# A change to a kernel

A Trainium2 kernel in raw Bass. Each change is traced through the code before it is run; then its result is given, and at the end why.

## The inputs

From the reference program:

~~~python
D_MODEL = 1024
BATCH = 1
SEQ = 256
DEPTH = 2
CTX_LEN = 256
GRID_W = 64
N_EVEN = (DEPTH + 1) // 2
N_ODD = DEPTH // 2
A_GROUPS = 4
A_GROUP_DIM = 128
A_WIDTH = A_GROUPS * A_GROUP_DIM
A_CHUNK = 128
B_HEADS = 4
B_HEAD_DIM = 128
B_WIDTH = B_HEADS * B_HEAD_DIM
B_CONV = 3
GDN_CHUNK = 64
AB_SPLITS = (A_WIDTH, 2 * A_WIDTH, 2 * A_WIDTH + 3 * B_WIDTH, 2 * A_WIDTH + 4 * B_WIDTH,
             2 * A_WIDTH + 4 * B_WIDTH + 2 * B_HEADS)
AB_IN = 2 * A_WIDTH + 4 * B_WIDTH + 4 * B_HEADS
AB_MIX = A_WIDTH + B_WIDTH
C_HEADS = 8
C_NOPE = 128
C_ROPE = 64
C_VDIM = 128
C_Q_LORA = 384
C_KV_LORA = 256
C_IN = C_Q_LORA + C_KV_LORA + C_ROPE
Q_BLOCK = 128
ROPE_THETA = 10000.0
D_FF = 2816
FFN_CONV = 3
EPS = 1e-6
DEPTH_2 = 1
HEAD_DIM = 64
MIX_WIDTH = D_MODEL
N_HEADS_A = (MIX_WIDTH // 2) // HEAD_DIM
N_HEADS_B = (MIX_WIDTH // 2) // HEAD_DIM
D_NOPE = HEAD_DIM
D_ROPE = HEAD_DIM // 2
KV_RANK = 2 * HEAD_DIM
V_DIM = HEAD_DIM
IDX_HEADS = 8
IDX_DIM = HEAD_DIM
TOPK_MAX = 256
def setup_inputs(seed=0):
    out = dict(first_inputs(seed))
    for name, value in second_inputs(seed + 1).items():
        if name != "x":
            out[name + "_2"] = value
    return out
def setup_inputs(seed=0):
    import zlib
    import numpy as np
    out = dict(_drawn_inputs(seed))
    spreads = {}
    factors = {'a_ln_g': 5.429,
     'a_ln_b': 7.828,
     'b_norm_g': 3.759,
     'mla_q_norm_g': 8.0,
     'mla_kv_norm_g': 4.925,
     'kv_norm_g_2': 8.0,
     'norm_cross_g_2': 8.0,
     'norm_mem_g_2': 8.0,
     'norm_mlp_g_2': 9.67,
     'norm_final_g_2': 7.434}
    for name, (base, spread) in spreads.items():
        noise = np.random.default_rng([zlib.crc32(name.encode()), seed]).standard_normal(out[name].shape)
        drawn = base * np.exp(spread * noise) if base else spread * noise
        out[name] = __import__('jax').numpy.asarray(drawn.astype(out[name].dtype))
    for name, factor in factors.items():
        out[name] = (out[name] * factor).astype(out[name].dtype)
    return out
~~~

## The kernel

This version passes the check below. Parts that the changes do not touch are left out, as marked.

~~~python
import math
from contextlib import ExitStack
import concourse.bass as bass
from concourse import mybir
P = 128
D = 1024
KC = D // P
SEQ = 256
T2 = 2 * SEQ
D_FF = 2816
FC = D_FF // P
D_FF_2 = 4096
HEADS = 4
EPS = 1e-6
NEG = -1e30
TAKEN = -3e38
BLOCK_CHUNKS = 8
BLOCK = BLOCK_CHUNKS * P
# ... lines 19 to 21 left out
COL_AT = {}
_n = 0
for _name, _w in COLS:
    COL_AT[_name] = _n
    _n += _w
NCOLS = _n
# ... lines 28 to 51 left out
NORMS = [("n1_0", 8, T2), ("n2_0", 8, T2), ("n1_1", 8, T2), ("cq", 3, SEQ), ("ckv", 2, T2), ("mem", 8, SEQ), ("n2_1", 8, SEQ), ("mix", 8, SEQ),
         ("final1", 8, SEQ), ("kv2", 1, SEQ), ("cross", 8, SEQ), ("mlp", 8, SEQ), ("final2", 8, SEQ)]
# ... lines 54 to 60 stand in the diff
NORM_C0, NORM_S0 = {}, {}
_c = _s = 0
for _name, _nc, _ in NORMS:
    NORM_C0[_name], NORM_S0[_name] = _c, _s
    NORM_X0[_name] = _c - sum(n for m, n, _ in NORMS[:NORM_I[_name]] if m in UNSCALED)
    _c += _nc
# ... lines 67 to 72 stand in the diff
MOD_IN, MOD_UP = 24, UP_MODS * FC // 2
DN_MODS = [4, 4, 3, 3, 3, 3, 3, 0]
DN_FIRST = [MOD_IN + MOD_UP + sum(DN_MODS[:m]) for m in range(KC)]
# ... lines 76 to 114 left out
def lay_out(a):
# ... lines 116 to 125 left out
    def blocks(w, pad=0):
# ... lines 127 to 134 left out
        return b.reshape(P, n, BLOCK).transpose(1, 0, 2)
    def moving(w):
# ... lines 137 to 142 stand in the diff
    def wide(w):
        return np.concatenate([w, z(w.shape[0], -w.shape[1] % P)], axis=1)
# ... lines 145 to 164 left out
    assert [len(s) for s in stream] == [n for _, n, _ in STAGES]
# ... lines 166 to 168 left out
    cols = [np.stack([vec(a["c_ctx"]), vec(a["c"][0])], axis=2).reshape(P, -1),
# ... lines 170 to 176 left out
            vec(a["norm_mem_g_2"][0]), vec(a["norm_mlp_g_2"][0]), vec(a["norm_final_g_2"]), np.full((P, 1), EPS, f), np.ones((P, 1), f)]
    gdn, late = tables()
# ... lines 179 to 185 stand in the diff
        "cols": np.ascontiguousarray(np.concatenate(cols, axis=1)),
        "gdn_tables": gdn, "late_tables": late, "ident": np.eye(P, dtype=f),
# ... lines 188 to 193 left out
DONE_BLOCK, DONE_TILE = {}, {}
def count_signals():
    n = 0
    for name, nb, nt in STAGES:
        b, t = B0[name], T0[name]
        if name in ("uq", "ukv_k"):
            per = 3 if name == "uq" else 2
# ... lines 201 to 223 left out
def two_blocks_kernel(nc, x_in, mem_in, a_head, a_stream, cond_rows, w_stream, cols, gdn_tables, late_tables, ident, ws_t, bs_row, ln_rows, w_uk, w_uv, out):
    F32, F32R = mybir.dt.float32, mybir.dt.float32r
    ALU, ACT, AXES = mybir.AluOpType, mybir.ActivationFunctionType, mybir.AxisListType
    ds = bass.ds
    ctx = ExitStack()
    with ctx:
        base = -(-nc.sbuf_base // 64) * 64
        end = nc.sbuf_usable_end // 32 * 32
        cursor = [base]
        def place(name, shape, dt=F32):
            size = 4
            for s in shape[1:]:
                size *= s
            size = -(-size // 32) * 32
            t = nc.alloc_sbuf_tensor_at(name, shape, dt, offset=cursor[0])
            cursor[0] += size
            assert cursor[0] <= end, (name, cursor[0] - end)
            return t
# ... lines 242 to 246 left out
        X = place("x", [P, KC, T2])
        C = place("cols_sb", [P, NCOLS])
        MOD = place("mod", [P, 2, 6, KC, 2])
        GM = place("gains", [P, 2, 2, KC, 2])
        ID = place("ident_sb", [P, P])
        ONES = place("ones", [P, P])
        STD = place("std", [P, T2])
        SM = place("small", [P, 72])
        XP = place("conv_in", [P, 2, 2, SEQ + 2])
        tmp_at = cursor[0]
        TMP = place("tmp", [P, KC, T2])
        after_tmp = cursor[0]
# ... lines 259 to 268 stand in the diff
        A32 = place("act", [P, T2])
        cursor[0] = after_tmp
        SQN = place("squares_n1_1", [P, KC, T2])
        cursor[0] = tmp_at + 4 * T2 * 4
        CB1 = place("cond_rows1", [P, 2, D])
        cursor[0] = tmp_at
# ... lines 275 to 278 left out
        cursor[0] = tmp_at
# ... lines 280 to 286 left out
        cursor[0] = decay_at
        VN = place("v_new", [P, 2, HEADS, P])
        SD = place("state_decayed", [P, 2, HEADS, P])
        cursor[0] = decay_at
        ONQ = place("out_squares", [P, HEADS, SEQ])
        cursor[0] = decay_at
# ... lines 293 to 298 stand in the diff
        GTOK = place("g_tok", [P, 4, 40])
        GC = place("g_cum", [P, 4, 2, 8])
# ... lines 301 to 306 left out
        inverse_at = cursor[0]
        WT = place("w_t", [P, 4, HEADS, P])
# ... lines 309 to 314 stand in the diff
        TU = place("inv_u", [P, 4, HEADS, P])
        squares_at = cursor[0]
        ATT = place("attn_t", [P, 4, HEADS, P])
        QG0 = place("qg0", [P, 2, HEADS, P])
        S = place("state", [P, 2, HEADS, P])
        AT = place("a_halves", [P, 4, HEADS, 64])
        AX = place("a_cross", [P, 2, HEADS, 64])
        cursor[0] = squares_at
        SQK = place("k_squares", [P, 4, T2])
        cursor[0] = after_tmp
# ... lines 325 to 328 left out
        cursor[0] = zone
# ... lines 330 to 332 left out
        cursor[0] = zone
# ... lines 334 to 345 left out
        cursor[0] = late
        AH1 = place("act_high1", [P, FC, SEQ], F32R)
        AL1 = place("act_low1", [P, FC, SEQ], F32R)
        cursor[0] = late
# ... lines 350 to 354 left out
        IX = place("index", [P, 2, SEQ])
        RL = place("relu", [P, 2, SEQ])
        AM = place("top_mask", [P, 2, SEQ])
        WE = place("w_eff", [P, 2, 8])
# ... lines 359 to 365 left out
        cursor[0] = late
        QC = place("cross_q", [P, 8, SEQ])
        cursor[0] = late
# ... lines 369 to 371 left out
        cursor[0] = a_ring_at
        WH2 = place("w_high2", [P, 2, BLOCK], F32R)
        cursor[0] = late_end
        WL2 = place("w_low2", [P, 2, BLOCK], F32R)
        cursor[0] = tmp_at
# ... lines 377 to 383 left out
        def slot_before(n):
            late_block = n - B0["in1"]
            return n - 2 if late_block < 2 else B0["in1"] - 1 if late_block < 4 else n - 4
# ... lines 387 to 400 stand in the diff
        def bank(i, a, b):
            return BK[i][:, 0:a * b].rearrange("p (a b) -> p a b", a=a)
# ... lines 403 to 408 left out
        def sem(name):
            return ctx.enter_context(nc.semaphore(name))
# ... lines 411 to 425 stand in the diff
        names = ("l2_sq l2_ss l2_log g_fac g_rows g_in g_soft g_tr g_tok g_cs g_cum g_exp gb_r gb_d gb_e gb_at gb_ax gb_q gb_k "
                 "gv_t gv_vb gv_k u_zero lv_ct lv_m lv_m1 lv_x lv_tu lv_tc uw_ready u_out w_out on_sq on_ss on_root on_std on_bc on_n on_y on_hi y_b "
                 "vt_t vt_out ln_mean ln_sq ln_std ln_r ln_n ln_g ln_v sp_s sp_b sp_y sp_hi y_a").split()
        G = {n: sem(n) for n in names}
        sc_w, sc_v, sc_s, sc_state, sc_o, sc_out, sc_sd = ([sem(f"{n}{d}") for d in range(2)] for n in (
# ... lines 431 to 433 left out
        A = {n: sem(n) for n in names}
# ... lines 435 to 475 left out
        def q_decayed(st, q):
            tl, d = q // 2, q % 2
            at = st * SEQ + tl * P
            return QG0[:, tl, :, :] if d == 0 else QKV[:, 0:HEADS, at:at + P]
        GATES, UV_AT, GATE_AT = 12, 13, 21
# ... lines 481 to 503 left out
        def first_pair(st, k):
            if st == 0 or k % 2:
# ... lines 506 to 511 stand in the diff
        block = ctx.enter_context(nc.Block())
        @block.tensor
        def _(pe):
            mm = nc.tensor.matmul
            def mm3(out_, wh, wl, xh, xl, first, last):
                mm(out_, wh, xh, start=first, stop=False)
                mm(out_, wh, xl, start=False, stop=False)
                return mm(out_, wl, xh, start=False, stop=last)
# ... lines 520 to 526 stand in the diff
                for k in range(KC):
                    w = slice(k * P, (k + 1) * P)
                    last = mm3(PL[t % 2][:, 0:width], wh(n)[:, w], wl(n)[:, w], HH[:, k, x], HL[:, k, x], k == 0, k == KC - 1)
                last.then_inc(pe_done, 1)
            def first_tiles(name, x, width, ready, order=None):
                n, t = B0[name], T0[name]
                behind = 3 if lead(name) == 2 else 2
                order = order or [(j, k) for step in range(KC + behind) for j, k in ((0, step), (1, step - behind)) if 0 <= k < KC]
                for j, k in order:
                    if k == 0:
                        weights(n + j)
                        free_bank(t + j)
                    if j == 0:
                        pe.wait_ge(*ready(k))
                    w = slice(k * P, (k + 1) * P)
                    last = mm3(PL[(t + j) % 2][:, 0:width], wh(n + j)[:, w], wl(n + j)[:, w], HH[:, k, x], HL[:, k, x], k == 0, k == KC - 1)
                    if k == KC - 1:
                        last.then_inc(pe_done, 1)
            def h_ready(name):
                return lambda k: (n_lo, NORM_S0[name] + k + 1)
            def norm_sum(name, c=0, count=1):
                _, nch, width = NORMS[NORM_I[name]]
                chunks = [0, *range(EARLY, nch)] if name in SUMMED else range(nch)
                for k in chunks:
                    if name in SUMMED and k == 0:
                        pe.wait_ge(n_early, (EARLY - 1) * (SUMMED.index("final1" if name == "mix" else name) + 1))
                    else:
                        pe.wait_ge(n_sq, sq_count(name, k))
                    for t in range(width // P):
                        last = mm(SUMS[t][:, c:c + 1], squares(name, k)[:, t * P:(t + 1) * P], ONES[:, 0:1], start=(k == 0), stop=(k == nch - 1))
                if count:
                    last.then_inc(n_ss, count)
            def norm_spread(name):
                pe.wait_ge(n_std, NORM_I[name] + 1)
                for t in range(NORMS[NORM_I[name]][2] // P):
                    last = mm(BK[0][:, t * P:(t + 1) * P], STD[:, 8 + t:9 + t].to_broadcast([P, P]), ID[:], start=True, stop=True)
                last.then_inc(n_bc, 1)
# ... lines 564 to 594 stand in the diff
                tl, d, z = q // 2, q % 2, 4 * st + q
# ... lines 596 to 918 left out
            def moving(name, xh, xl, x0, some, toks, per_tile):
                for b in some:
                    n = B0[name] + b
                    weights(n)
                    first, final = b % per_tile == 0, b % per_tile == per_tile - 1
                    for tok in range(toks):
                        t = T0[name] + (b // per_tile) * toks + tok
                        if first:
                            free_bank(t)
                        for kk in range(2):
                            k = 2 * (b % per_tile) + kk
                            x = slice(x0 + tok * P, x0 + (tok + 1) * P)
                            w = slice(kk * 512, (kk + 1) * 512)
                            o = PL[t % 2][:]
                            mm(o, xh[:, k, x], wh(n)[:, w], start=(first and kk == 0), stop=False)
                            mm(o, xh[:, k, x], wl(n)[:, w], start=False, stop=False)
                            last = mm(o, xl[:, k, x], wh(n)[:, w], start=False, stop=(final and kk == 1))
                        last.then_inc(pe_done, 1)
# ... lines 937 to 1098 left out
            def dsa_values(h, qt, pt, nk):
                at = h // 4 * SEQ + qt * P
# ... lines 1101 to 1150 left out
            def down2(i):
                for m in range(2):
                    t = T0["dn2"] + m
                    free_bank(t, 2 * i)
                    for k in range(32):
# ... lines 1156 to 1161 left out
                        if k % 8 == 7:
                            last.then_inc(pe_done, 1)
# ... lines 1164 to 1167 left out
        def _(sp):
            def load_w(n, off=0):
                sp.dma_start(RAW[:, n % 4, :], w_stream[n + off]).then_inc(w_landed[n % 4], 16)
            def next_w(s, off=0):
                sp.wait_ge(w_low, s + 1 + off)
                load_w(s + 4, off)
            def load_a(j, off=0):
# ... lines 1175 to 1208 stand in the diff
            with sp.Fori(0, 3) as i:
                for s in range(4):
                    next_w(B0["out0"] + s, 4 * i)
# ... lines 1212 to 1232 left out
            for k in range(0, KC, 4):
                sp.wait_ge(n_xn, NORM_X0["final2"] + k + 4)
                sp.dma_start(out[:, k:k + 4, :], X[:, k:k + 4, LAT]).then_inc(out_done, 16)
            sp.wait_ge(out_done, 32)
# ... lines 1237 to 1243 stand in the diff
            nc.gpsimd.memset(PROD0[:, 1:2], 0.0).then_inc(m_acc, 1)
            def sum_early(*names):
                for k in range(1, EARLY):
                    for j, name in enumerate(names):
                        before = (EARLY - 1) * SUMMED.index(names[0])
                        pool.wait_ge(n_sq, sq_count(name, k))
# ... lines 1250 to 1257 stand in the diff
                tl, z = q // 2, 4 * st + q
                tok = slice(st * SEQ + tl * P, st * SEQ + (tl + 1) * P)
# ... lines 1260 to 1266 left out
            for st in range(2):
# ... lines 1268 to 1295 left out
                if st == 0:
                    for t in range(4):
# ... lines 1298 to 1300 left out
                        nc.gpsimd.tensor_tensor(x, x, LNR[:, 1, :, :], ALU.add).then_inc(G["ln_v"], 1)
            for d in range(2):
                pool.wait_ge(sc_s[d], 3)
            for t in range(4):
                tok = slice(t * P, (t + 1) * P)
                pool.wait_ge(G["sp_hi"], t + 1)
# ... lines 1307 to 1313 stand in the diff
            pool.wait_ge(n_xn, NORM_X0["n1_1"] + 8)
            pool.dma_start(X[:, :, CTX], mem_in).then_inc(mem_ready, 16)
            sum_early("n2_1")
            sum_early("mix", "final1")
            pool.wait_ge(tile_out, T0["dn1"] + KC + 2)
# ... lines 1319 to 1350 left out
        def streams(name):
            return [(CTX, 0), (LAT, 1)] if NORMS[NORM_I[name]][2] == T2 else [(CTX, 1)]
        @block.scalar
        def _(act):
            f = nc.scalar.activation
            steps = [0]
            def link(ins):
                steps[0] += 1
                ins.then_inc(act_step, 1)
                act.wait_ge(act_step, steps[0])
            def split(n, off=0):
# ... lines 1362 to 1369 stand in the diff
            def norm_start(name):
                i = NORM_I[name]
                f(SM[:, 32 + i:33 + i], col("one"), ACT.Sqrt)
                if NORM_S0[name]:
                    act.wait_ge(n_lo, NORM_S0[name])
                if i:
                    act.wait_ge(n_xn, NORM_X0[name])
# ... lines 1377 to 1387 left out
            def norm_high(name, some=None):
                _, nch, width = NORMS[NORM_I[name]]
                if name not in SPLIT:
                    return
                for k in some or range(nch):
# ... lines 1393 to 1399 stand in the diff
                    else:
                        f(norm_dst(name, k, 0), TMP[:, k, 0:width], ACT.Copy).then_inc(n_hi, 1)
# ... lines 1402 to 1404 left out
            def norm(name, ready):
                norm_start(name)
                for k in range(NORMS[NORM_I[name]][1]):
                    square(name, k, ready(k))
                norm_end(name)
            def chunk_squares(name, k, ready):
                if name == "final1":
                    act.wait_ge(*ready)
                    f(squares("mix", k), norm_src("mix", k), ACT.Square, scale=col("final1", k)).then_inc(n_sq, 1)
                square(name, k, ready)
            def residuals(name, per, then):
                norm_start("mix" if then == "final1" else then)
                for m in range(KC + 1):
                    if m:
                        if then in UNSCALED:
                            act.wait_ge(tile_out, T0[name] + m + 2)
                            f(norm_dst(then, m - 1, 0), X[:, m - 1, LAT], ACT.Identity, scale=col(then, m - 1)).then_inc(n_hi, 1)
# ... lines 1422 to 1426 left out
                    norm_end(then)
            def conv_in(t, k, cv, taps, width, it=0, per=0):
# ... lines 1429 to 1459 stand in the diff
                if t < 8:
# ... lines 1461 to 1463 left out
            def gate_rows():
# ... lines 1465 to 1468 left out
                f(SM[:, 2:3], col("one"), ACT.Copy).then_inc(tile_out, 1)
# ... lines 1470 to 1472 left out
                f(GB[0:8, :], GB[0:8, :], ACT.Ln, bias=C[0:8, COL_AT["one"]:COL_AT["one"] + 1]).then_inc(G["g_in"], 1)
# ... lines 1474 to 1582 left out
            def up(layer, ah, width):
                name = f"up{layer}"
                cv, taps = 12 + 2 * FC * layer, COL_AT["fconv"] + 2 * FC * 3 * layer
# ... lines 1586 to 1590 left out
                def silu(p, i):
                    act.wait_ge(conv_done, cv + 2 * p + 3 + 4 * i)
                    f(SG[:, 0:width], C1[:, 0, 0:width], ACT.Silu).then_inc(silu_done, 1)
                def high(p, i):
                    act.wait_ge(act_done, FC * layer + p + 1 + 2 * i)
                    f(ahf[:, ds(p * width + 2 * width * i, width)], A32[:, 0:width], ACT.Copy).then_inc(act_hi, 1)
                def step(i, first=False):
# ... lines 1598 to 1601 left out
                    more(0, i)
# ... lines 1603 to 1609 stand in the diff
                    taps_of(2, i)
# ... lines 1611 to 1802 left out
        def _(dve):
            v = nc.vector
            steps = [0]
            def link(ins):
                steps[0] += 1
                ins.then_inc(dve_step, 1)
                dve.wait_ge(dve_step, steps[0])
            def low(n, off=0):
                if n >= NBLK:
                    return
                dve.wait_ge(w_high, n + 1 + off)
                v.tensor_tensor(wl(n), RAW[:, n % 4, :], wh(n), ALU.subtract).then_inc(w_low, 1)
            def modulation(first, n, b=None):
                bias = C[:, COL_AT["ada_b"] + first:COL_AT["ada_b"] + first + n].unsqueeze(2).to_broadcast([P, n, 2])
                o = MODF[:, 2 * first:2 * (first + n)].rearrange("p (m s) -> p m s", s=2)
                products = o if b is None else BK[b][:, 0:2 * n].rearrange("p (m s) -> p m s", s=2)
                return v.tensor_tensor(o, products, bias, ALU.add)
            def gains(layer, which):
                at = COL_AT["norm1" if which == 0 else "norm2"] + KC * layer
                g = C[:, at:at + KC].unsqueeze(2).to_broadcast([P, KC, 2])
                return v.scalar_tensor_tensor(GM[:, layer, which, :, :], MOD[:, layer, 3 * which + 1, :, :], 1.0, g, ALU.add, ALU.mult)
            def norm_factor(name):
                i = NORM_I[name]
                nt = NORMS[i][2] // P
                dve.wait_ge(n_root, i + 1)
                v.reciprocal(STD[:, 8:8 + nt], STD[:, 0:nt]).then_inc(n_std, 1)
# ... lines 1829 to 1836 stand in the diff
                    dve.wait_ge(n_hi, NORM_S0[name] + k + 1)
# ... lines 1838 to 1843 left out
                    last.then_inc(n_lo, 1)
                for k in range(nch):
                    src = norm_src(name, k)
                    o = TMP[:, k, 0:width] if name in SPLIT else src
                    if name in MODULATED:
                        for x, s in streams(name):
                            ins = v.scalar_tensor_tensor(o[:, x], src[:, x], GM[:, layer, part // 3, k, s:s + 1], BK[0][:, x], ALU.mult, ALU.mult)
                    else:
                        gain = {"cq": "mla_q", "ckv": "mla_kv"}.get(name, name)
                        ins = v.scalar_tensor_tensor(o, src, col(gain, k), BK[0][:, 0:width], ALU.mult, ALU.mult)
# ... lines 1854 to 1861 left out
                v.tensor_tensor(gain, C[:, COL_AT["final1"]:COL_AT["final1"] + KC], C[:, COL_AT["mix"]:COL_AT["mix"] + KC], ALU.mult)
# ... lines 1863 to 1876 left out
                        v.tensor_tensor(norm_dst("mix", k - 1, 1), TMP[:, k - 1, CTX], norm_dst("mix", k - 1, 0), ALU.subtract).then_inc(n_lo, 1)
            def conv(t, k, cv, taps, width, it=0, per=0):
                n = width // SEQ
                o = C1[:, k % 2, 0:width].rearrange("p (s t) -> p s t", s=n)
                dve.wait_ge(tile_out, t + 3 + per * it)
                v.scalar_tensor_tensor(o, XP[:, k % 2, 0:n, 0:SEQ], C[:, ds(taps + 3 * k + 3 * per * it, 1)], o, ALU.mult, ALU.add).then_inc(conv_mid, 1)
                dve.wait_ge(conv_mid, cv + k + 1 + per * it)
                v.scalar_tensor_tensor(o, XP[:, k % 2, 0:n, 2:SEQ + 2], C[:, ds(taps + 3 * k + 2 + 3 * per * it, 1)], o, ALU.mult, ALU.add).then_inc(conv_done, 1)
            def add(name, m, gate, width, it=0, per=0):
                t = T0[name] + m
                blocks = DONE_TILE[T0[name] + 1] - DONE_TILE[T0[name]]
                dve.wait_ge(pe_done, DONE_TILE[t] + blocks * per * it)
                for x, s in ([(CTX, 0), (LAT, 1)] if width == T2 else [(LAT, 1)]):
                    o = XF[:, ds(m * T2 + x.start + per * T2 * it, SEQ)]
                    y = PL[t % 2][:, x if width == T2 else CTX]
                    if gate is None:
                        last = v.tensor_tensor(o, o, y, ALU.add)
                    else:
# ... lines 1895 to 1922 stand in the diff
                for s, o in enumerate((products[:], w)):
                    if s == 0:
                        dve.wait_ge(m_acc, 2 * j + 1 + 2 * off)
# ... lines 1926 to 1935 stand in the diff
                dve.wait_ge(G["gb_r"], z + 1)
# ... lines 1937 to 1955 left out
            for t in range(GATES, 24):
# ... lines 1957 to 1966 left out
                if t == 14:
                    dve.wait_ge(G["g_in"], 1)
                    link(v.scalar_tensor_tensor(GA[0:8, :], GA[0:8, :], 0.0, GB[0:8, :], ALU.max, ALU.add))
                    v.tensor_scalar(GT[0:8, :], GA[0:8, :], SM[0:8, 4:5], -1.0, ALU.mult, ALU.mult).then_inc(G["g_soft"], 1)
# ... lines 1971 to 1977 stand in the diff
                    by_q, by_k = (LR[:, :, 4 * i:4 * i + 4].unsqueeze(2).to_broadcast([P, 4, 2, HEADS]) for i in range(2))
# ... lines 1979 to 1988 left out
                    v.tensor_tensor(BR, by_k, by_q, ALU.subtract).then_inc(G["g_cum"], 1)
            def last_modulations(k):
                if k == 3:
                    dve.wait_ge(m_acc, 2 + 2 * MOD_IN)
# ... lines 1993 to 2046 left out
            for st in range(2):
# ... lines 2048 to 2089 left out
                for k in range(2):
# ... lines 2091 to 2096 left out
                    for d in range(2 if n < 3 else 0):
                        dve.wait_ge(sc_s[d], n + 1)
                        if n:
                            dve.wait_ge(sc_sd[d], n)
                            ins = v.tensor_tensor(S[:, d, :, :], SD[:, d, :, :], bank(2 + d, 4, P), ALU.add)
                        else:
                            ins = v.tensor_copy(S[:, d, :, :], bank(2 + d, 4, P))
                        ins.then_inc(sc_state[d], 1)
                    for d in range(2):
# ... lines 2106 to 2109 left out
                        ins = v.tensor_copy(o, new) if k == 0 else v.tensor_tensor(o, o, new, ALU.add)
# ... lines 2111 to 2124 left out
            def up(layer, ah, al, width):
                name = f"up{layer}"
                cv, taps = 12 + 2 * FC * layer, COL_AT["fconv"] + 2 * FC * 3 * layer
# ... lines 2128 to 2202 left out
            norm("n2_0")
            up(0, AH0, AL0, T2)
# ... lines 2205 to 2211 stand in the diff
            norm("cq")
# ... lines 2213 to 2217 left out
            def rotate(tiles, r0, some):
                for i in some:
# ... lines 2220 to 2224 left out
                    v.tensor_tensor(x, x, RT[:, i % 2, :], ALU.add).then_inc(A["rp_d"], 1)
# ... lines 2226 to 2284 left out
                    v.scalar_tensor_tensor(x, x, col("final1", k), BK[0][:, LAT], ALU.mult, ALU.mult).then_inc(n_xn, 1)
            def index_sum(b):
                for c in index_at(b):
# ... lines 2288 to 2292 left out
                    if h == 0:
                        ins = v.tensor_scalar(ix, rl, WE[:, qt, h:h + 1], None, ALU.mult)
                    else:
                        ins = v.scalar_tensor_tensor(ix, rl, WE[:, qt, h:h + 1], ix, ALU.mult, ALU.add)
# ... lines 2297 to 2306 left out
            for j in range(SIDE):
                low((B0["xk"] + j if j < 8 else B0["xv"] + j - 8) + lead("xk"))
                index_sum(4 + j)
                if j == TOP_AT[0]:
                    dve.wait_ge(A["ix_a"], 16)
                    for qt in range(2):
                        ins = v.tensor_tensor(IX[:, qt, 0:(1 + qt) * P], IX[:, qt, 0:(1 + qt) * P], causal[:, qt, 0:(1 + qt) * P], ALU.add)
# ... lines 2314 to 2319 left out
                if j == TOP_AT[-1] + 1:
                    for qt in range(2):
                        ins = v.tensor_scalar(AM[:, qt, 0:(1 + qt) * P], IX[:, qt, 0:(1 + qt) * P], -2e38, NEG, ALU.is_gt, ALU.mult)
# ... lines 2323 to 2400 left out
~~~

## The check

Each version is built for the chip and then run in the instruction-level simulator with its race detector on. The run must end, and the outputs must be finite and agree with the reference within bounds. A version can fail by a data race, a semaphore race, a deadlock, NaN or inf, wrong values, a read of memory that it has not written, or a refusal by the build. The simulator fills memory that was never written with NaN and refuses most reads of bytes that still belong to an earlier tile.

## Change 1, to the kernel above

~~~diff
--- before.py
+++ after.py
@@ -54,7 +54,7 @@
 NORM_I = {n: i for i, (n, _, _) in enumerate(NORMS)}
 SPLIT = {"n1_0", "n2_0", "n1_1", "cq", "ckv", "n2_1", "mix", "cross", "mem", "mlp"}
 MODULATED = {"n1_0": (0, 0), "n2_0": (0, 3), "n1_1": (1, 0), "n2_1": (1, 3)}
-SUMMED = ("n1_0", "n2_0", "n1_1", "n2_1", "mix", "final1", "cross", "mlp", "final2")
+SUMMED = ("n2_0", "n1_1", "n2_1", "mix", "final1", "cross", "mlp", "final2")
 EARLY = KC - 2
 UNSCALED = ("cross", "mlp")
 NORM_X0 = {}
@@ -67,6 +67,9 @@
     _s += _nc if _name in SPLIT else 0
 A_FIRST = 16
 A_COLS = 8
+FRONT = 4
+ROW_RING = 5
+COL_RING = 3
 A_ALL = 96
 STREAMED = A_ALL - A_FIRST
 UP_MODS = 3
@@ -137,6 +140,9 @@
         k, m = w.shape
         b = w.reshape(k // 256, 2, P, m // 512, 512).transpose(3, 0, 2, 1, 4)
         return b.reshape(-1, P, BLOCK)
+    def column_pairs(w):
+        k, m = w.shape
+        return w.reshape(2, 4, P, m // 256, 256).transpose(3, 0, 2, 1, 4).reshape(-1, P, BLOCK)
     def rows_of(w):
         k, m = w.shape
         return w.T.reshape(m // P, P, k)
@@ -179,7 +185,7 @@
     return {
         "x_in": np.concatenate([tr(a["ctx"][0]), tr(a["x"][0])], axis=2),
         "mem_in": tr(a["mem_2"][0]),
-        "a_head": moving(a["ada_w"][0][:, :A_COLS * P]),
+        "a_head": column_pairs(a["ada_w"][0][:, :A_COLS * P]),
         "a_stream": np.concatenate([rows_of(a["ada_w"][0][:, A_COLS * P:]), rows_of(a["ada_w"][1])]),
         "cond_rows": np.tile(np.stack([a["c_ctx"], a["c"][0]])[None], (P, 1, 1)),
         "w_stream": np.concatenate(stream),
@@ -259,10 +265,6 @@
         HH = place("h_high", [P, KC, T2], F32R)
         HL = place("h_low", [P, KC, T2], F32R)
         zone = cursor[0]
-        cursor[0] = after_tmp
-        A16 = place("a_first", [P, A_FIRST, BLOCK])
-        MR = place("mod_rows", [2, 2, 512])
-        CW = place("cond_wide", [P, KC, P])
         cursor[0] = tmp_at
         C1 = place("conv_mid", [P, 2, T2])
         SG = place("silu_g", [P, T2])
@@ -293,6 +295,7 @@
         LNR = place("ln_rows_sb", [P, 2, 4, P])
         cursor[0] = zone
         QKV = place("qkv", [P, 12, T2])
+        uv_at = cursor[0]
         UV = place("uv", [P, 8, T2])
         GATE = place("gate", [P, 4, T2])
         GTAB = place("gdn_tab", [P, NGDN])
@@ -309,6 +312,13 @@
         cursor[0] = inverse_at
         CB0 = place("cond_rows0", [P, 2, D])
         PROD0 = place("mod_products0", [P, D])
+        AROW = place("a_rows", [P, ROW_RING, BLOCK])
+        cursor[0] = uv_at
+        ACOL = place("a_cols", [P, COL_RING, 2, BLOCK])
+        cursor[0] = zone + FRONT * T2 * 4
+        WHF = place("w_high_front", [P, 2, BLOCK], F32R)
+        WLF = place("w_low_front", [P, 2, BLOCK], F32R)
+        assert cursor[0] <= uv_at
         cursor[0] = inverse_at
         TTH = place("inv_t_u", [P, 2, 4, HEADS, 64])
         TT, TH = TTH[:, 0, :, :, :], TTH[:, 1, :, :, :]
@@ -387,14 +397,21 @@
         def lead(name):
             return 2 if B0[name] < B0["in1"] else 3
         def wh(n):
+            if 2 <= n < FRONT:
+                return WHF[:, n - 2, :]
             return WH[:, slot(n), :] if slot(n) < 2 else WH2[:, slot(n) - 2, :]
         def wl(n):
+            if 2 <= n < FRONT:
+                return WLF[:, n - 2, :]
             return WL[:, slot(n), :] if slot(n) < 2 else WL2[:, slot(n) - 2, :]
         PLS = ctx.enter_context(nc.psum_tensor("proj", [P, 2, 512], F32))
         BKS = ctx.enter_context(nc.psum_tensor("bank", [P, 6, 512], F32))
         PL = [PLS[:, i, :] for i in range(2)]
         BK = [BKS[:, i, :] for i in range(6)]
-        MROWS = [BK[1], BK[5]]
+        SHIFTS = (BK[1], BK[5])
+        SC = SM[:, 48:64]
+        def first_bank(t):
+            return BK[t] if 2 <= t < FRONT else PL[t % 2]
         ROWS = [(BK[0], BK[1]), (PL[0], PL[1])]
         SUMS = [BK[i] for i in (0, 2, 3, 4)]
         OUT_BANKS = (PL, BK[0:2])
@@ -411,15 +428,15 @@
         cols_in, x_ready, gdn_in, ws_in, late_in, uk_in, mem_ready, out_done = map(
             sem, ("cols_in", "x_ready", "gdn_in", "ws_in", "late_in", "uk_in", "mem_ready", "out_done"))
         dn_scaled = sem("dn_scaled")
-        a_first = [sem(f"a_first{i}") for i in range(4)]
-        a_rows = [sem(f"a_rows{i}") for i in range(4)]
+        a_cols = [sem(f"a_cols{i}") for i in range(COL_RING)]
+        a_rows = [sem(f"a_rows{i}") for i in range(ROW_RING)]
+        cond_spread, shifted, mod_front = map(sem, ("cond_spread", "shifted", "mod_front"))
         m_front = sem("m_front")
         w_landed = [sem(f"w_landed{i}") for i in range(4)]
         a_landed = [sem(f"a_landed{i}") for i in range(2)]
-        w_high, w_low, pe_done, tile_out, a_used = map(sem, ("w_high_ready", "w_low_ready", "pe_done", "tile_out", "a_used"))
-        cond_ready, mod_ready, init, m_sum, m_rows, m_acc = map(
-            sem, ("cond_ready", "mod_ready", "init", "m_sum", "m_rows", "m_acc"))
-        rows_in = [sem(f"rows_in{i}") for i in range(2)]
+        w_high, w_low, pe_done, tile_out = map(sem, ("w_high_ready", "w_low_ready", "pe_done", "tile_out"))
+        cond_ready, mod_ready, init, m_acc = map(sem, ("cond_ready", "mod_ready", "init", "m_acc"))
+        rows_in = sem("rows_in")
         n_sq, n_early, n_ss, n_root, n_std, n_bc, n_xn, n_hi, n_lo = map(sem, ("n_sq", "n_early", "n_ss", "n_root", "n_std", "n_bc", "n_xn", "n_hi", "n_lo"))
         conv_mid, conv_done, silu_done, act_done, act_hi, act_lo = map(sem, ("conv_mid", "conv_done", "silu_done", "act_done", "act_hi", "act_lo"))
         dve_step, act_step = sem("dve_step"), sem("act_step")
@@ -506,6 +523,7 @@
                 return pair_of(2 if st else 2 + 2 * (k % 2))
             return PLS[:, :, 0:4 * 64].rearrange("p s (h j) -> p s h j", h=HEADS)
         TURNS = [(3, 8), (16, 20)]
+        IN_MODS = {12: (8, 9), 13: (10, 11), 14: (12,), 15: (13, 14), 16: (15,), 17: (16, 17), 18: (18,), 19: (19, 20), 20: (21,), 21: (22,), 22: (23,)}
         NLEV = 7
         LEVELS = [(lev, q) for lev in range(NLEV) for q in range(4)]
         NSTEP = len(LEVELS)
@@ -520,7 +538,7 @@
             def weights(n, off=0):
                 pe.wait_ge(w_low, n + 1 + off)
             def free_bank(t, off=0):
-                pe.wait_ge(tile_out, t + 1 + off)
+                pe.wait_ge(tile_out, (t - 1 if FRONT <= t < FRONT + 2 else t + 1) + off)
             def tile(n, t, x, width, off=0):
                 weights(n, off)
                 free_bank(t, off)
@@ -564,31 +582,66 @@
             def norm(name):
                 norm_sum(name)
                 norm_spread(name)
+            def front_shift(g, some=(0, 1)):
+                for c in some:
+                    if c == 0:
+                        pe.wait_ge(a_cols[g % COL_RING], 16 * (g // COL_RING + 1))
+                        if g >= 2:
+                            pe.wait_ge(mod_front, g - 1)
+                    for k in range(KC):
+                        at = k % 4 * 256 + c * P
+                        last = mm(SHIFTS[g % 2][:, 2 * c:2 * c + 2], ACOL[:, g % COL_RING, k // 4, at:at + P], SC[:, 2 * k:2 * k + 2], start=(k == 0), stop=(k == KC - 1))
+                    if c == 1:
+                        last.then_inc(shifted, 1)
+            def front(j, *chunks):
+                for k in chunks:
+                    if k == 0:
+                        weights(j)
+                        if j < 2:
+                            free_bank(j)
+                    pe.wait_ge(n_lo, NORM_S0["n1_0"] + k + 1)
+                    w = slice(k * P, (k + 1) * P)
+                    last = mm3(first_bank(j)[:], wh(j)[:, w], wl(j)[:, w], HH[:, k, :], HL[:, k, :], k == 0, k == KC - 1)
+                    if k == KC - 1:
+                        last.then_inc(pe_done, 1)
+            pe.wait_ge(cols_in, 32)
+            pe.wait_ge(cond_ready, 1)
+            for s in range(2):
+                for h in range(2):
+                    for k in range(4):
+                        c = 2 * (4 * h + k) + s
+                        last = mm(BK[1 + 2 * s + h][:, k * P:(k + 1) * P], SC[:, c:c + 1].to_broadcast([P, P]), ID[:], start=True, stop=True)
+                    last.then_inc(cond_spread, 1)
             pe.wait_ge(init, 1)
-            pe.wait_ge(cond_ready, 1)
-            for g in range(2):
-                for k in range(KC):
-                    if k % 4 == 0:
-                        pe.wait_ge(a_first[2 * g + k // 4], 16)
-                    if g == 1 and k == 4:
-                        norm_spread("n1_0")
-                    last = mm(MROWS[g][:], CW[:, k, :], A16[:, 4 * g + k // 2, k % 2 * 512:(k % 2 + 1) * 512], start=(k == 0), stop=(k == KC - 1))
-                last.then_inc(m_sum, 1)
-                if g == 0:
-                    norm_sum("n1_0")
-            pe.wait_ge(cols_in, 32)
-            for m in range(A_COLS):
-                pe.wait_ge(m_rows, m // 4 + 1)
-                nc.tensor.transpose(BK[1][:, 2 * m:2 * m + 2], MR[0:2, m // 4, m % 4 * P:(m % 4 + 1) * P], ID[0:2, 0:2]).then_inc(a_used, 1)
-            first_tiles("in0", slice(0, T2), T2, h_ready("n1_0"))
-            for s in (2, 3):
-                tile(s, s, slice(0, T2), T2)
+            pe.wait_ge(cond_ready, 2)
+            norm_sum("n1_0")
+            front_shift(0, (0,))
+            norm_spread("n1_0")
+            front_shift(0, (1,))
+            front_shift(1)
+            front(0, 0, 1)
+            front(1, 0, 1)
+            front_shift(2)
+            front(0, 2, 3)
+            front(1, 2, 3)
+            front_shift(3)
+            front(2, 0, 1, 2, 3)
+            front(0, 4, 5)
+            front(1, 4, 5)
+            front(2, 4, 5)
+            front(3, 0, 1, 2, 3, 4, 5)
+            front(0, 6)
+            front(1, 6)
+            for j in range(2):
+                front(j, 7)
+            for j in range(2, FRONT):
+                front(j, 6, 7)
             def lengths(j):
                 pe.wait_ge(G["l2_sq"], j + 1)
                 for t in range(4):
                     last = mm(BK[4][:, 8 * t + j:8 * t + j + 1], squared(j)[:, t * P:(t + 1) * P], ONES[:, 0:1], start=True, stop=True)
                 last.then_inc(G["l2_ss"], 1)
-            for t in range(4, GATES):
+            for t in range(FRONT, GATES):
                 tile(t, t, slice(0, T2), T2)
                 lengths(t - 4)
             def rows(st, q):
@@ -1175,34 +1228,46 @@
                 if j >= 2:
                     sp.wait_ge(m_acc, 2 * j + 2 * off)
                 sp.dma_start(AR[:, j % 2, :], a_stream[A_FIRST - A_COLS + j + off]).then_inc(a_landed[j % 2], 16)
-            sp.dma_start(CB0[:], cond_rows).then_inc(rows_in[0], 16)
+            sp.dma_start(C[:], cols).then_inc(cols_in, 16)
+            sp.dma_start(ID[:], ident).then_inc(cols_in, 16)
             sp.dma_start(X[:], x_in).then_inc(x_ready, 16)
             def load_cols(g):
-                m = slice(2 * g, 2 * g + 2)
-                sp.dma_start(A16[:, m, :], a_head[m].rearrange("m p n -> p m n")).then_inc(a_first[g], 16)
-            def load_rows(g):
-                m = slice(2 * g, 2 * g + 2)
-                sp.dma_start(A16[:, A_COLS + 2 * g:A_COLS + 2 * g + 2, :], a_stream[m].rearrange("m p n -> p m n")).then_inc(a_rows[g], 16)
+                if g >= COL_RING:
+                    sp.wait_ge(shifted, g - COL_RING + 1)
+                sp.dma_start(ACOL[:, g % COL_RING, :, :], a_head[2 * g:2 * g + 2].rearrange("m p n -> p m n")).then_inc(a_cols[g % COL_RING], 16)
+            def load_row(m):
+                if m >= ROW_RING:
+                    sp.wait_ge(m_front, 2 * (m - ROW_RING + 1))
+                sp.dma_start(AROW[:, m % ROW_RING, :], a_stream[m]).then_inc(a_rows[m % ROW_RING], 16)
+            load_row(0)
+            load_row(1)
             load_cols(0)
-            load_rows(0)
+            load_row(2)
+            load_w(0)
             load_cols(1)
-            load_rows(1)
-            load_rows(2)
+            load_w(1)
+            load_row(3)
+            load_row(4)
             load_cols(2)
-            load_rows(3)
+            load_w(2)
+            load_row(5)
+            load_row(6)
             load_cols(3)
-            for n in range(4):
-                load_w(n)
+            load_w(3)
+            load_row(7)
             load_a(0)
             load_a(1)
-            with sp.Fori(0, 5) as i:
+            for s in range(FRONT):
+                next_w(s)
+            with sp.Fori(0, 2) as i:
                 for s in range(4):
-                    next_w(s, 4 * i)
+                    next_w(s + FRONT, 4 * i)
                     load_a(s + 2, 4 * i)
-            for s in range(20, 25):
+            for s in range(GATES, 25):
                 next_w(s)
-                if s < 22:
-                    load_a(s + 2)
+                for j in IN_MODS.get(s, ()):
+                    if j + 2 < MOD_IN:
+                        load_a(j + 2)
             up_at = MOD_IN
             load_a(up_at)
             load_a(up_at + 1)
@@ -1237,7 +1302,6 @@
         @block.gpsimd
         def _(pool):
             nc.gpsimd.memset(ONES[:], 1.0).then_inc(init, 1)
-            nc.gpsimd.memset(CW[:], 0.0).then_inc(init, 1)
             for k in range(2):
                 nc.gpsimd.memset(XP[:, k, :, 0:SEQ + 2:SEQ + 1], 0.0).then_inc(conv_done, 1)
             nc.gpsimd.memset(PROD0[:, 0:1], 0.0).then_inc(m_acc, 1)
@@ -1250,8 +1314,7 @@
                         if k > 1:
                             pool.wait_ge(n_early, before + len(names) * (k - 2) + j + 1)
                         nc.gpsimd.tensor_tensor(squares(name, 0), squares(name, 0), squares(name, k), ALU.add).then_inc(n_early, 1)
-            sum_early("n1_0")
-            pool.wait_ge(mod_ready, 1)
+            pool.wait_ge(mod_front, KC // 2)
             pool.dma_start(GTAB[:], gdn_tables).then_inc(gdn_in, 16)
             pool.wait_ge(gdn_in, 16)
             def decayed(st, q):
@@ -1307,7 +1370,7 @@
                 nc.gpsimd.tensor_tensor(HL[:, 0:4, tok], UV[:, 0:4, tok], HH[:, 0:4, tok], ALU.subtract).then_inc(G["y_a"], 1)
             sum_early("n2_0")
             pool.wait_ge(n_lo, NORM_S0["n2_0"] + KC)
-            pool.dma_start(CB1[:], cond_rows).then_inc(rows_in[1], 16)
+            pool.dma_start(CB1[:], cond_rows).then_inc(rows_in, 16)
             sum_early("n1_1")
             pool.wait_ge(tile_out, T0["dn0"] + KC + 2)
             pool.dma_start(LTAB[:], late_tables).then_inc(late_in, 16)
@@ -1362,8 +1425,8 @@
                 if n >= NBLK:
                     return
                 act.wait_ge(w_landed[n % 4], 16 * (n // 4 + 1) + 4 * off)
-                if n >= 2:
-                    act.wait_ge(pe_done, DONE_BLOCK[slot_before(n)] + off)
+                if n >= FRONT:
+                    act.wait_ge(pe_done, DONE_BLOCK[slot_before(n) if n >= FRONT + 2 else n - FRONT] + off)
                 f(wh(n), RAW[:, n % 4, :], ACT.Copy).then_inc(w_high, 1)
             def done(t, off=0):
                 act.wait_ge(pe_done, DONE_TILE[t] + off)
@@ -1393,7 +1456,7 @@
                     act.wait_ge(n_xn, NORM_X0[name] + k + 1)
                     if name in MODULATED:
                         layer, part = MODULATED[name]
-                        act.wait_ge(mod_ready, {"n1_0": 1, "n2_0": 2}.get(name, 3))
+                        act.wait_ge(*((mod_front, k // 2 + 1) if name == "n1_0" else (mod_ready, 1 if name == "n2_0" else 2)))
                         for x, s in streams(name):
                             last = f(norm_dst(name, k, 0)[:, x], TMP[:, k, x], ACT.Identity, bias=MOD[:, layer, part, k, s:s + 1])
                         last.then_inc(n_hi, 1)
@@ -1429,31 +1492,27 @@
                 act.wait_ge(pe_done, DONE_TILE[t] + per * it)
                 act.wait_ge(conv_done, cv + k + 1 + per * it)
                 n = width // SEQ
-                f(XP[:, k % 2, 0:n, 1:SEQ + 1], PL[t % 2][:, 0:width].rearrange("p (s t) -> p s t", s=n), ACT.Copy)
-                f(C1[:, k % 2, 0:width], PL[t % 2][:, 0:width], ACT.Identity, scale=C[:, ds(taps + 3 * k + 1 + 3 * per * it, 1)]).then_inc(tile_out, 1)
-            act.dma_start(C[:], cols).then_inc(cols_in, 16)
-            act.dma_start(ID[:], ident).then_inc(cols_in, 16)
+                f(XP[:, k % 2, 0:n, 1:SEQ + 1], first_bank(t)[:, 0:width].rearrange("p (s t) -> p s t", s=n), ACT.Copy)
+                f(C1[:, k % 2, 0:width], first_bank(t)[:, 0:width], ACT.Identity, scale=C[:, ds(taps + 3 * k + 1 + 3 * per * it, 1)]).then_inc(tile_out, 1)
             act.wait_ge(cols_in, 32)
-            cond = C[:, COL_AT["cond"]:COL_AT["cond"] + 16]
-            act.wait_ge(init, 2)
-            f(CW[:, :, 0:2], cond.rearrange("p (k s) -> p k s", s=2), ACT.Silu).then_inc(cond_ready, 1)
-            act.wait_ge(rows_in[0], 16)
-            f(CB0[:], CB0[:], ACT.Silu).then_inc(cond_ready, 1)
+            f(SC, C[:, COL_AT["cond"]:COL_AT["cond"] + 16], ACT.Silu).then_inc(cond_ready, 1)
             norm_start("n1_0")
             for k in range(KC):
                 square("n1_0", k, (x_ready, 16))
             norm_root("n1_0")
-            for g in range(2):
-                if g == 1:
-                    split(0)
-                    split(1)
-                act.wait_ge(m_sum, g + 1)
-                f(MR[0:2, g, :], MROWS[g][0:2, :], ACT.Copy).then_inc(m_rows, 1)
             for j in range(2):
                 f(SM[:, j:j + 1], col("one"), ACT.Copy).then_inc(tile_out, 1)
-            norm_high("n1_0")
+            split(0)
+            split(1)
+            norm_high("n1_0", (0, 1))
+            split(2)
+            norm_high("n1_0", (2, 3))
+            split(3)
+            norm_high("n1_0", (4, 5))
+            norm_high("n1_0", (6, 7))
             for t in range(GATES):
-                split(t + 2)
+                if t < 2 or t >= FRONT:
+                    split(t + FRONT if t < 2 else t + 2)
                 conv_in(t, t, 0, COL_AT["bconv"], T2)
                 act.wait_ge(conv_done, t + 3)
                 f(QKV[:, t, :], C1[:, t % 2, :], ACT.Silu).then_inc(silu_done, 1)
@@ -1603,7 +1662,7 @@
                     taps_of(1, i)
                     more(1, i)
                     if first and layer == 0:
-                        act.wait_ge(rows_in[1], 16)
+                        act.wait_ge(rows_in, 16)
                         f(CB1[:], CB1[:], ACT.Silu).then_inc(cond_ready, 1)
                     silu(0, i)
                     act.wait_ge(silu_done, 12 + FC * layer + 1 + 2 * i)
@@ -1829,8 +1888,7 @@
             def norm(name):
                 i = NORM_I[name]
                 _, nch, width = NORMS[i]
-                if name != "n1_0":
-                    norm_factor(name)
+                norm_factor(name)
                 dve.wait_ge(n_bc, i if name == "final2" else i + 1)
                 layer, part = MODULATED.get(name, (0, 0))
                 def low_part(k):
@@ -1895,28 +1953,66 @@
                         g = MODF[:, ds((gate * KC + m) * 2 + s + 2 * per * it, 1)]
                         last = v.scalar_tensor_tensor(o, y, g, o, ALU.mult, ALU.add)
                 last.then_inc(tile_out, 1)
-            dve.wait_ge(cond_ready, 2)
-            dve.wait_ge(m_acc, 2)
-            for m in range(A_FIRST - A_COLS):
-                if m % 2 == 0:
-                    dve.wait_ge(a_rows[m // 2], 16)
-                w = A16[:, A_COLS + m, :]
+            def front_sums(m):
+                dve.wait_ge(a_rows[m % ROW_RING], 16 * (m // ROW_RING + 1))
+                w = AROW[:, m % ROW_RING, :]
                 for s, o in enumerate((PROD0[:], w)):
                     if m and s == 0:
                         dve.wait_ge(m_front, 2 * m - 1)
                     v.scalar_tensor_tensor(o, w, 1.0, CB0[:, s, :], ALU.mult, ALU.mult,
                                            accum_out=MODF[:, 2 * (A_COLS + m) + s:2 * (A_COLS + m) + s + 1]).then_inc(m_front, 1)
-                if m == 3:
-                    norm_factor("n1_0")
-            dve.wait_ge(m_front, 2 * (A_FIRST - A_COLS))
-            link(modulation(A_COLS, A_FIRST - A_COLS))
-            gains(0, 0)
+            def front_modulation(g):
+                k = 2 * g
+                dve.wait_ge(m_front, 2 * k + 4)
+                link(modulation(A_COLS + k, 2))
+                at = COL_AT["norm1"] + k
+                v.scalar_tensor_tensor(GM[:, 0, 0, k:k + 2, :], MOD[:, 0, 1, k:k + 2, :], 1.0, C[:, at:at + 2].unsqueeze(2).to_broadcast([P, 2, 2]), ALU.add, ALU.mult)
+                dve.wait_ge(shifted, g + 1)
+                modulation(k, 2, (1, 5)[g % 2]).then_inc(mod_front, 1)
+                dve.wait_ge(mod_front, g + 1)
+            def front_chunks(g):
+                for k in (2 * g, 2 * g + 1):
+                    for x, s in streams("n1_0"):
+                        ins = v.scalar_tensor_tensor(TMP[:, k, x], X[:, k, x], GM[:, 0, 0, k, s:s + 1], BK[0][:, x], ALU.mult, ALU.mult)
+                    ins.then_inc(n_xn, 1)
+                for k in (2 * g, 2 * g + 1):
+                    dve.wait_ge(n_hi, NORM_S0["n1_0"] + k + 1)
+                    for x, s in streams("n1_0"):
+                        last = v.scalar_tensor_tensor(HL[:, k, x], TMP[:, k, x], MOD[:, 0, 0, k, s:s + 1], HH[:, k, x], ALU.add, ALU.subtract)
+                    last.then_inc(n_lo, 1)
+            for s in range(2):
+                for h in range(2):
+                    dve.wait_ge(cond_spread, 2 * s + h + 1)
+                    ins = v.tensor_copy(CB0[:, s, h * 512:(h + 1) * 512], BK[1 + 2 * s + h][:])
+            ins.then_inc(cond_ready, 1)
+            dve.wait_ge(cond_ready, 2)
+            dve.wait_ge(m_acc, 2)
+            front_sums(0)
+            front_sums(1)
+            front_sums(2)
+            norm_factor("n1_0")
             low(0)
+            dve.wait_ge(n_bc, 1)
+            front_modulation(0)
+            front_chunks(0)
             low(1)
-            dve.wait_ge(a_used, A_COLS)
-            modulation(0, A_COLS, 1).then_inc(mod_ready, 1)
-            dve.wait_ge(mod_ready, 1)
-            norm("n1_0")
+            front_sums(3)
+            front_modulation(1)
+            front_chunks(1)
+            front_sums(4)
+            low(2)
+            front_sums(5)
+            front_modulation(2)
+            front_chunks(2)
+            low(3)
+            front_sums(6)
+            front_sums(7)
+            front_modulation(3)
+            front_chunks(3)
+            for t in range(FRONT):
+                if t < 2:
+                    low(t + FRONT)
+                conv(t, t, 0, COL_AT["bconv"], T2)
             def mod_tile(j, cond, products, off=0):
                 dve.wait_ge(a_landed[j % 2], 16 * (j // 2 + 1) + 8 * off)
                 w = AR[:, j % 2, :]
@@ -1926,10 +2022,10 @@
                     v.scalar_tensor_tensor(o, w, 1.0, cond[:, s, :], ALU.mult, ALU.mult,
                                            accum_out=MODF[:, ds(2 * (A_FIRST + j) + s + 2 * off, 1)]).then_inc(m_acc, 1)
             dve.wait_ge(cond_ready, 2)
-            with dve.Fori(0, 3) as i:
+            with dve.Fori(0, 2) as i:
                 for s in range(4):
-                    low(s + 2, 4 * i)
-                    conv(s, s, 0, COL_AT["bconv"], T2, i, 4)
+                    low(s + 6, 4 * i)
+                    conv(s + FRONT, s + FRONT, 0, COL_AT["bconv"], T2, i, 4)
                     mod_tile(s, CB0, PROD0, 4 * i)
             def decays(st, q):
                 tl, d, z = q // 2, q % 2, 4 * st + q
@@ -1971,7 +2067,7 @@
                 if t in ROWS_AT:
                     decays(0, ROWS_AT[t])
                     triangles(0, ROWS_AT[t])
-                for j in ((t,) if t < 19 else (19, 20) if t == 19 else (t + 1,) if t < 23 else ()):
+                for j in IN_MODS.get(t, ()):
                     mod_tile(j, CB0, PROD0)
                 if t == 16:
                     cum, total = GC[:, :, :, 0:4], GC[:, :, :, 4:8]
@@ -2205,7 +2301,7 @@
             dve.wait_ge(m_acc, 2 + 2 * (MOD_IN + MOD_UP))
             link(modulation(A_FIRST + MOD_IN, MOD_UP))
             down(0, T2)
-            dve.wait_ge(mod_ready, 3)
+            dve.wait_ge(mod_ready, 2)
             norm("n1_1")
             low(B0["in1"] + 2)
             rest("in1", 0, 4)
~~~

### Trace

1. Hunks in order.
- `SUMMED` drops `n1_0`; new `FRONT`=4, `ROW_RING`=5, `COL_RING`=3; `column_pairs` relays `a_head`.
- `A16`, `MR`, `CW` go. `AROW` (20 KiB) follows `PROD0`, `ACOL` (24 KiB) is at `uv_at`, `WHF`/`WLF` (8 KiB each) at `zone`+8 KiB.
- `wh`/`wl` route blocks 2 and 3; `SHIFTS`, `SC`=`SM[:, 48:64]` and `first_bank` (tiles 2, 3 in BK[2], BK[3]) are new.
- Semaphores: `a_cols`, `a_rows`, `cond_spread`, `shifted`, `mod_front`; `a_first`, `a_used`, `m_sum`, `m_rows` go; `rows_in` becomes single.
- PE: condition spread, `front_shift`, `front`, `free_bank`. SP: load order, `IN_MODS`. Pool: one `init` memset, wait on `mod_front`. ACT: `split`, `norm_high`, conv order. DVE: `front_sums`, `front_modulation`, `front_chunks`, loops; `mod_ready` thresholds drop by one.

2. Layout of `a_head`. `reshape(2, 4, P, m // 256, 256).transpose(3, 0, 2, 1, 4)` gives block 2g+half, with column (k%4)*256+j. The matmul reads `ACOL[:, g % COL_RING, k // 4, at:at + P]` with `at = k % 4 * 256 + c * P`. These agree, and the block count is 4*2=8 as before. The result [128, 2] lands in columns 2c+s, which is the "(m s)" view in `modulation(k, 2, ...)`.

3. Condition rows. `cols` stacks the two conditions on axis 2, so `SC` index is 2k+s; PE takes `c = 2 * (4 * h + k) + s`. A broadcast column against `ID` yields cond[n] in every row, copied to `CB0[:, s, h*512...]`. Banks are 1+2s+h = 1..4. DVE waits `cond_spread` 1..4 and raises `cond_ready` to 2; PE waits for 2 before `norm_sum` writes BK[0,2,3,4] or `front_shift(0)` writes BK[1]. `cond_ready` 1 can come only from ACT, since DVE's increment needs PE, which waited on 1. `CB1` later makes it 3, as before. Both operands are fp32 in SBUF, which TensorE may read.

4. Is `n1_0` summed properly? Outside `SUMMED`, chunks are 0..7, each behind `n_sq`, one group per bank. Pool no longer adds them. `before` and the PE wait both use `SUMMED.index`, so `n2_0` starts at `n_early` 0 consistently. The bodies of `squares` and `sq_count` are left out.

5. Can `front_shift` disturb its other column group? The Trainium skill's PSUM page says a first matmul clears the written bits of the whole bank but not its data. Group c=0 is complete before c=1 starts, so its data stays. For g=2 on BK[1], PE waits `mod_front` 1, and g=3 on BK[5] waits 2; those increments ride on the DVE reads of the same banks. No collision.

6. PSUM for tiles. Four accumulation groups are open at once, in PL[0], PL[1], BK[2], BK[3], all different banks. BK[2]/BK[3] last held sums; ACT read them before `n_root`, which leads to `n_std`, `n_bc`, `n_lo`, and `front(2, 0...)` waits `n_lo`. Tile 4 waits `tile_out` 3, and two initial increments plus `conv_in(0)` make 3, so PL[0] is free. Tile 5 waits 4. Tile 6 waits 7, which is after `conv_in(4)`; this also puts the reads of BK[2] and BK[3] in the past before later bank users. `pe_done` rises in order 0,1,2,3, matching `DONE_TILE`.

7. Rings. Row 5 reuses slot 0 after `m_front` 2, row 7 slot 2 after 6; both front sums of the old row are done. The waits on `a_rows` are 16, then 32. `load_cols(3)` waits `shifted` 1, then PE waits `a_cols[0]` 32. `PROD0` reuse waits 2m-1, which is the last `PROD0` write. Two DMAs never share a pending count in these rings.

8. Does the front deadlock? SP needs nothing through `load_row(4)`, `load_cols(2)`, `load_w(2)`. DVE does rows 0..2, the root, `low(0)`; ACT has `split(0)`. PE spreads after `n_std`; shifts 0 and 1 need loaded columns. `front_modulation(0)` needs `m_front` 4 and `shifted` 1. `front_chunks(0)` needs `n_hi` 1, 2; ACT reaches them after `split(1)` once `mod_front` is 1. Next, `low(1)`, row 3, `m_front` 8, `shifted` 2. PE's `front(1, 0, 1)` needs `w_low` 2, already issued by DVE before it needs `shifted` 3. ACT's `split(3)` needs `w_landed[3]`, behind `m_front` 4 and `shifted` 1. Group 3 needs `m_front` 16 and `shifted` 4; `front_shift(3)` stands before `front(2, ...)` and needs only `mod_front` 2. The chain ends with `n_lo` 8.

9. Weight slots. `split(4)` waits for block 0, `split(5)` for block 1, since `n - FRONT`; `split(6)` uses `slot_before`=4. ACT splits 4, 5 at t=0, 1, none at 2, 3, then t+2: 6..13. DVE lows 4, 5, then `low(s + 6, 4 * i)` gives 6..13. `conv(s + FRONT, ..., i, 4)` covers t=4..11 with even offsets, so bank and buffer parity hold. SP's first four `next_w` load 4..7; the loop waits `w_low` 5..12 and loads 8..15; then s=12..24.

10. Modulation tiles. The DVE loop does 0..7, `IN_MODS` 8..23 in order, each once. SP loads 0, 1, then 2..9 in the loop, then j+2 for j=8..21, ending at 23. At t=12 tile 9 was loaded after tile 7; at t=13 tiles 10, 11 follow tiles 8, 9 at s=12; at t=17 tile 17 follows tile 15 at s=16; at t=19 tile 20 follows tile 18. `load_a` waits 2j, and `m_acc` is 2+2(j-1)=2j after tile j-2. No cycle; the last tile remains at t=22, so the life of `CB0` is unchanged.

11. Do the new buffers meet live ones? `WHF`+`WLF` take `zone`+8..24 KiB, exactly `QKV` tiles 4..11, and end at `uv_at`, so the assert holds. `QKV` tiles 0..3 lie below, so ACT may write them while PE still reads block 3. `QKV[:, 4, :]` is written after `pe_done` of tile 4, after block 3 on PE. `ACOL` equals `UV`+`GATE` (16+8 KiB), whose uses by `UV_AT`, `GATE_AT` come from t=13. `AROW` spans `inverse_at`+12..32 KiB, over parts of `TU`, `ATT`/`SQK`, `QG0`, `S`. `mod_front` 4 follows `m_front` 16, and both Pool's start and ACT's `norm_high("n1_0", (6, 7))` wait on it, so later writers there follow the last row read. The region already ran to about 38 KiB, so no space is added. Where squares of q go is left out.

12. `SC` in `SM`: norm columns are 32..44, so 48..63 are apart; other uses of `SM` are partly left out. PE's last read of `SC` is `front_shift(3)`.

13. Chunk data. `GM` per pair is written before `modulation(k, 2, ...)`, and DVE waits on `mod_front` after both. ACT's bias read waits `mod_front` k//2+1 and `n_xn` k+1; DVE's low part waits `n_hi` k+1. `C1` overwrites `TMP` only after `pe_done` 1, which needs `n_lo` 8. `mod_ready` loses its first increment, and the visible waits drop to 1 and 2.

14. No printed line gives a fault. The riskiest access is ACT writing `QKV` over `WHF`/`WLF` early, closed by `act.wait_ge(pe_done, DONE_TILE[t] + per * it)` at t=4 and the offset `zone + FRONT * T2 * 4`. The forecast is a pass, with residual risk in the unseen uses of `SM` and the squares.

Verdict before the run: it passes the check (chance of passing: 85 in 100).

### Result

The version passed the check. It also gave the right result on a Trainium2 chip.

## Why change 1 passed

A near version failed with a data race:

~~~text
RaceCondition: Single-core race (core 0)
WRITE(a_ring_52) without proper synchronization with prior op WRITE(a_ring_52) that updates a_landed0 to 32, but this WRITE only waited on a_landed0 >= 16. Both are SDMA packets (numbered per (queue, engine) ring, over the whole run, in the order their producers registered them): prior is packets on HWDGE queue of SP (qSPDynamicHW) engines 0,1,2,3,4,5,6,7,8,9,10,11,12,13,14,15 (#26 on engine 0); current is packets on HWDGE queue of SP (qSPDynamicHW) engines 0,1,2,3,4,5,6,7,8,9,10,11,12,13,14,15 (#30 on engine 0): same ring (engine 0), but no packet from #26 up to (not including) #30 carries DM [cut]
[cut]
~~~

From that version to this one:

~~~diff
--- before.py
+++ after.py
@@ -1260,8 +1260,8 @@
             for s in range(FRONT):
                 next_w(s)
-            with sp.Fori(1, 3) as i:
+            with sp.Fori(0, 2) as i:
                 for s in range(4):
-                    next_w(s, 4 * i)
-                    load_a(s - 2, 4 * i)
+                    next_w(s + FRONT, 4 * i)
+                    load_a(s + 2, 4 * i)
             for s in range(GATES, 25):
                 next_w(s)
~~~

The easiest place to break was the rewritten SP loop that refills the two-slot ring `AR`. In `load_a`, the wait on the old tile sits behind `if j >= 2:`, which tests only the Python index `j`, not `j + off`.

This version calls `load_a(s + 2, 4 * i)`, so j is 2..5 and `sp.wait_ge(m_acc, 2 * j + 2 * off)` is issued on every trip. For tile 4 it waits for 8: two memsets plus two increments from each of tiles 0, 1 and 2. DVE's `mod_tile(2)` itself waited for `a_landed0` 32, so tile 2 has landed and been read before its slot is rewritten.

The near version used `sp.Fori(1, 3)` with `load_a(s - 2, 4 * i)`. The tiles are the same, 2..9, but j is -2..1, so the guard drops every wait. The message shows a write to the ring after the one that takes `a_landed0` to 32, with only 16 known; likely tile 4 over tile 2. `next_w` is equivalent in both: `w_low` 5..12.

The code gives the guard. The DMA page gives the rule that one queue does not order two DMAs and that a slot needs the full count.

The trace in hindsight. Step 10 decided the point the near version breaks: "`load_a` waits 2j", with 2+2(j-1)=2j recounted correctly, though it did not examine the `if j >= 2:` guard that makes the wait exist. Step 14 named a different riskiest access, `QKV` over `WHF`/`WLF`.

Step 8 is false in "needs only `mod_front` 2": `front_shift(3)` also waits for `a_cols[0]` at 32, and stands behind `front(0, 2, 3)` and `front(1, 2, 3)`, which need `n_lo` up to 4. The chain still ends.

Steps 4, 11 and 12 left open the bodies of `squares` and `sq_count`, the squares of q and other uses of `SM`; the pass shows no fault there in the simulator, and the chip run gave the right result.

To carry over. When a software-pipelined loop is re-based between the Python index and the runtime offset, check each helper's build-time guard such as `if j >= 2:` with the index actually passed: the same tiles can be loaded with the ring's wait silently left out.
